# A change to a kernel

A Trainium2 kernel in raw Bass. Each change is traced through the code before it is run; then its result is given, and at the end why.

## The inputs

From the reference program:

~~~python
D_MODEL = 1024
BATCH = 1
SEQ = 512
DEPTH = 2
DEC_BATCH = 8
DEC_SEQ = 1
PAST_LEN = 1024
PAGE_SIZE = 128
HEAD_DIM = 64
ROT_DIM = HEAD_DIM // 4
ROPE_THETA = 500000.0
NSA_HEADS = 8
NSA_GROUPS = 2
NSA_HPG = NSA_HEADS // NSA_GROUPS
CMP_STRIDE = 16
CMP_BLOCK = 2 * CMP_STRIDE
SEL_BLOCK = 64
TOP_N = 16
WINDOW = 512
SB_HEADS = 4
FOX_HEADS = 4
FORGET_BIAS_INIT = 3.0
Q_BLOCK = 128
NSA_W = NSA_HEADS * HEAD_DIM
NSA_KV_W = NSA_GROUPS * HEAD_DIM
SB_W = SB_HEADS * HEAD_DIM
FOX_W = FOX_HEADS * HEAD_DIM
N_IN = NSA_W + 6 * NSA_KV_W + 3 * NSA_HEADS + 3 * SB_W + 3 * FOX_W + FOX_HEADS + 3 * D_MODEL
D_FF = ((8 * D_MODEL + 3 * 256 - 1) // (3 * 256)) * 256
SEL_FORCE_SCORE = 1.0e4
NEG_INF = -1.0e30
RMS_EPS = 1e-6
kernel_name = 'nsa_stickbreak_fox_hybrid_step'
~~~

The reference program's inputs, by name, type and shape:

~~~text
x_prompt: float32 [1, 512, 1024]
x_sample: float32 [8, 1, 1024]
cache_nsa_cmp_kv: float32 [2, 80, 128, 2, 2, 64]
cache_nsa_sel_kv: float32 [2, 80, 128, 2, 2, 64]
cache_sb_kv: float32 [2, 80, 128, 2, 4, 64]
cache_fox_kv: float32 [2, 80, 128, 2, 4, 64]
cache_fox_logf: float32 [2, 80, 128, 4]
state_nsa_win_kv: float32 [2, 8, 512, 2, 2, 64]
page_table: int32 [8, 8]
norm_mix_g: float32 [2, 1024]
norm_ffn_g: float32 [2, 1024]
norm_final_g: float32 [1024]
w_in: float32 [2, 1024, 5916]
b_forget: float32 [2, 4]
cmp_pos: float32 [2, 32, 64]
w_cmp_k: float32 [2, 2048, 64]
w_cmp_v: float32 [2, 2048, 64]
w_up_nsa: float32 [2, 512, 1024]
w_up_sb: float32 [2, 256, 1024]
w_up_fox: float32 [2, 256, 1024]
w_out: float32 [2, 1024, 1024]
w_ffn_gate: float32 [2, 1024, 2816]
w_ffn_up: float32 [2, 1024, 2816]
w_ffn_down: float32 [2, 2816, 1024]
~~~

## The kernel

This version passes the check below. Parts that the changes do not touch are left out, as marked.

~~~python
import concourse.bass as bass
from concourse import mybir
from contextlib import ExitStack
import numpy as np
P = 128
D = 1024
KD = D // P
SEQ, NS = 512, 8
T = SEQ + NS
H2 = T // 2
TT = SEQ // P
DEPTH = 2
PAST, PAGE = 1024, 128
NPG = PAST // PAGE
NPOOL = NS * NPG * 5 // 4
DH = 64
G = 2
STRIDE, CBLK = 16, 32
NCP = SEQ // STRIDE - 1
# ... lines 20 to 25 left out
NEG = -1.0e30
EPS = 1e-6
SCALE = DH ** -0.5
CMPK, CMPV, SELK, SELV, WINK, WINV, SBQ, SBK, SBV, FXQ, FXK, FXV = 4, 5, 6, 7, 8, 9, 10, 12, 14, 16, 18, 20
NT = 22
# ... lines 31 to 36 stand in the diff
CONST, _c = {}, 0
for _n, _w in (("ident", P), ("rot", P), ("upper", P), ("ones", 7 * P), ("later", P), ("nupper", P),
               ("nones", P), ("cos", T), ("sin", T), ("group", 64), ("row8", 8), ("row4", 8), ("mine", 8),
               ("blk", NBLK - 2), ("onehot", 4 * P), ("cmp01", TT * 32),
               ("mcausal", P), ("mstrict", P), ("mcmp", TT * 32)):
# ... lines 42 to 49 left out
RING = 3
# ... lines 51 to 57 left out
USLOTS = 6
# ... lines 59 to 95 left out
        self.first, self.last = [x[0] for x in ends], [x[-1] for x in ends]
# ... lines 97 to 100 left out
        self.before = {e: held[i - 4] for i, e in enumerate(held) if i >= 4}
# ... lines 102 to 159 left out
def u_dmas(u):
    return {"cmp": 4, "selk": 8, "selv": 8, "wink": 1, "winv": 1}.get(u[0], 4)
def layer_counts():
    items = len(ITEMS)
    ksteps = CMPT + len(TURNS)
# ... lines 165 to 171 stand in the diff
             pt_ev_a=MOVED_A[-1], pt_ev_d=MOVED_D[-1], pv_done=2 * len(SOFT), o_ev=8,
             sbz_ps=4, sb_ln=4, sb_sp=4, sbc_ps=4, sb_w=4, sb_pv=4,
             smm_a=NSTEP, smm_b=NSTEP,
             sc_ps=1, sc_nm=1, sc_exp=1, sc_p=1, pg_ps=1, drop=1, snew=3, s_ev=4, s_nm=3, s_exp=3, s_p=3,
             zt_ps=1, z_abs=1, z_sp=1, zc_ps=1, z_w=1, z_sum=1, dg=3,
# ... lines 177 to 181 left out
def build(nc, A, out):
    f32, bf16, i32 = mybir.dt.float32, mybir.dt.bfloat16, mybir.dt.int32
    ALU, ACT, AX = mybir.AluOpType, mybir.ActivationFunctionType, mybir.AxisListType
    PER = layer_counts()
    ctx = ExitStack()
    with ctx:
        def sb(name, shape, dt=f32):
            return ctx.enter_context(nc.sbuf_tensor(name, shape, dt))
        xT = sb("xT", [P, KD, T])
        hT = sb("hT", [P, KD, T])
        PT = sb("PT", [P, NT, T])
        ring = sb("ring", [P, RING, 4096])
# ... lines 194 to 205 left out
        gsmp = sb("gsmp", [NS, 28])
        lfn = sb("lfn", [P, TT, 4])
        lft = sb("lft", [P, TT, 4])
        lfs = sb("lfs", [NS, 4])
        lfst = sb("lfst", [NS, 4])
        g64 = sb("g64", [64, 3])
        l32 = sb("l32", [32, 1])
        bfb = sb("bfb", [P, DEPTH, 4])
        gam = sb("gam", [P, 2 * DEPTH + 1, KD])
        ncum = sb("ncum", [4, SEQ])
# ... lines 216 to 219 left out
        LF = sb("LF", [P, NPG, NS, 4])
# ... lines 221 to 223 left out
        vnew = sb("vnew", [NS, len(NATV), P])
# ... lines 225 to 227 left out
        pgt = sb("pgt", [1, NS * NPG], i32)
# ... lines 229 to 231 left out
        posL = sb("posL", [P, STRIDE])
        bfl = sb("bfl", [P, 4])
        ps = ctx.enter_context(nc.psum_tensor("ps", [P, 8, 512], f32))
        def ar(at, *shape):
            n = int(np.prod(shape))
            v = arena[:, at:at + n]
            if len(shape) == 1:
                return v
            names = "abcd"[:len(shape)]
            return v.rearrange(f"p ({' '.join(names)}) -> p {' '.join(names)}", **dict(zip(names, shape)))
# ... lines 242 to 248 stand in the diff
        WC = [ring[:, 0, 1024 * j:1024 * (j + 1)].rearrange("p (m e) -> p m e", m=STRIDE) for j in range(2)]
        PTb = ring[:, 0, :].rearrange("p (a b c) -> p a b c", a=2, b=TT)
        Pb = ring[:, 2, 0:2048].rearrange("p (a b c) -> p a b c", a=2, b=2)
        spb = [ring[:, 0, i * 1280:(i + 1) * 1280] for i in range(2)]
        wb = [ring[:, 0, 2560:3840], ar(2080, 1280)]
        Z = [ps[:, b:b + 3, :].rearrange("p b c -> p (b c)") for b in (0, 4)]
        ZSET = (0, 0, 0, 1)
        SS, PTs, SW, PTw = ar(0, 1025), ar(1028, NPG, 64), ar(1544, 513), ar(2060, 4, 64)
        SF, PTf = ar(2320, 1025), ar(3348, NPG, 32)
        za, zsp, zw = ar(3604, 256), ar(3860, 256), ar(4116, NPG, 32)
        acc = ar(0, 256)
        ZS = arena[64:96, 0:1024]
        LFP = ar(4880, 512)[0:NS * NPG]
        KT = [ar(5396, 2, 512), ar(2320, 2, 512)]
        dg = ar(4372, 3, 64)[0:64]
        DM, pcT, t17 = ar(4564, 160)[0:NS], ar(4724, 64)[0:64], ar(4788, 4, 20)[0:64]
        UP = ar(0, 12, T)
        FT = ar(0, 7, H2)
# ... lines 267 to 297 left out
        cum_fwd = cst[:, o0:o0 + 4 * P]
        o1 = CONST["ones"][0]
        cum_bwd = cst[:, o1:o1 + 8 * P]
        sems = {}
# ... lines 302 to 321 left out
        def at(eng, name, l, n):
            assert n >= 1, name
            return count(eng, l, PER[name], n + CREDIT.get(name, 0) + BASE.get(name, 0))
        def apart(eng):
            value = regs[eng.engine]["value"]
            eng.reg_add(value, value, 1)
            eng.reg_mul(value, value, 2)
# ... lines 329 to 378 left out
        def _(sp):
# ... lines 380 to 382 left out
            dma(xnat[:, 0:TT], A["x_prompt"][0].rearrange("(t p) d -> p t d", p=P)).then_inc(sems["const_in"], 16)
            dma(xnat[0:NS, TT], A["x_sample"].rearrange("b s d -> (b s) d")).then_inc(sems["const_in"], 16)
# ... lines 385 to 393 left out
            def load_chunk(l, n):
                ch = CHUNKS[n]
                m = (n - RING) % NCH
                if n == BEHIND:
                    sp.wait_ge(sems["pt_ps"], at(sp, "pt_ps", Layer(0), PER["pt_ps"]))
# ... lines 399 to 401 left out
                slot, sem = ring[:, n % RING, :], sems[f"w{n % RING}"]
                w_in = A["w_in"][l].rearrange("(k p) n -> p k n", p=P)
                def put(at, k, cols, src):
                    dma(slot[:, at:at + k * cols].rearrange("p (k n) -> p k n", k=k), src).then_inc(sem, 16)
                if ch == ("in", 0):
                    for g in range(G):
                        for t in range(4):
                            dst = slot.rearrange("p (k t g d) -> p k t g d", k=KD, g=G, d=DH)[:, :, t, g, :]
                            dma(dst, w_in[:, :, g * 256 + t * DH:g * 256 + (t + 1) * DH]).then_inc(sem, 16)
# ... lines 411 to 423 left out
                elif ch[0] == "up":
                    cs = slice(ch[1] * 512, ch[1] * 512 + 512)
                    for g in range(G):
                        dst = slot[g * DH:(g + 1) * DH, 0:2048].rearrange("d (t n) -> d t n", t=4)
                        src = A["w_up_nsa"][l].rearrange("(g t d) n -> g d t n", g=G, t=4)[g][:, :, cs]
                        dma(dst, src).then_inc(sem, 16)
                    dst = slot[:, 2048:3072].rearrange("p (k n) -> p k n", k=2)
                    dma(dst, A["w_up_sb"][l].rearrange("(k p) n -> p k n", p=P)[:, :, cs]).then_inc(sem, 16)
                    dst = slot[:, 3072:4096].rearrange("p (k n) -> p k n", k=2)
                    dma(dst, A["w_up_fox"][l].rearrange("(k p) n -> p k n", p=P)[:, :, cs]).then_inc(sem, 16)
# ... lines 434 to 443 left out
            def load_unit(l, n):
                kind, b, h = UNITS[n]
                m = n - USLOTS
                src = unit_read[m] if m >= 0 else unit_read[last_in[n % USLOTS]]
# ... lines 448 to 463 left out
                def free():
                    sp.wait_ge(sems[src[0]], at(sp, src[0], Layer(0 if m >= 0 else -1), src[1]))
                if kind == "fxk" and h == 1:
# ... lines 467 to 469 left out
                    for i in range(b * NPG, (b + 1) * NPG):
                        pg = page(i) if i > b * NPG else first
                        dma(LFP[i:i + 1, :], rows("cache_fox_logf")[bass.ds(l * NPOOL + pg, 1)]).then_inc(sems["lf_in"], 16)
# ... lines 473 to 509 left out
        def _(pe):
# ... lines 511 to 513 left out
            for name in ("p_6", "p_4", "v_sel", "v_fox", "v_sb"):
                pe.sem_inc(sems[name], PER[name])
            pe.wait_ge(sems["const_in"], 16 * 11)
            for k in range(KD):
# ... lines 518 to 521 left out
                for t in range(TT):
                    tp(ps[:, 2 * (k % 2), t * P:(t + 1) * P], xnat[:, t, k * P:(k + 1) * P], P)
                tp(ps[:, 2 * (k % 2) + 1, 0:NS], xnat[0:NS, TT, k * P:(k + 1) * P], NS).then_inc(sems["xt_ps"], 1)
# ... lines 525 to 533 left out
                mm(ps[:, bank, 0:H2], C("ones")[:, 0:P], sq[:, sums.place[sums.last[h]]], start=False, stop=True).then_inc(sems["sum_ps"], 1)
            def tile(b, pairs, before=lambda k: None):
                n = len(pairs)
                for k, (w, a) in enumerate(pairs):
                    before(k)
# ... lines 539 to 544 stand in the diff
                    if i in ROPE:
                        r = ROPE.index(i)
                        if r >= 1:
                            pe.wait_ge(sems["rope_done"], at(pe, "rope_done", l, r))
                        if i == WINK:
                            pe.wait_ge(sems["gate_ev"], at(pe, "gate_ev", l, 1))
                        mm(ps[:, 4, 0:H2], rot, PT[:, i, 0:H2], start=True, stop=True)
                        mm(ps[:, 5, 0:H2], rot, PT[:, i, H2:T], start=True, stop=True).then_inc(sems["rot_ps"], 1)
                def nat(i):
                    if i not in NAT:
                        return
                    n = NAT.index(i)
                    if i in ROPE:
                        pe.wait_ge(sems["rope_done"], at(pe, "rope_done", l, ROPE.index(i) + 1))
                    if n >= 2:
                        pe.wait_ge(sems["nat_ev"], at(pe, "nat_ev", l, n - 1))
                    for t in range(TT):
                        last = tp(ps[:, 6 + n % 2, t * P:(t + 1) * P], PT[:, i, t * P:(t + 1) * P], P)
                    last.then_inc(sems["nat_ps"], 1)
                for i in range(NT):
# ... lines 565 to 567 left out
                    if i >= 2:
                        pe.wait_ge(sems["proj_ev"], at(pe, "proj_ev", l, i - 1))
# ... lines 570 to 572 left out
                    for t in (1, 0) if i == 0 else ():
                        for m in range(2):
# ... lines 575 to 580 left out
                            elif m == 0:
# ... lines 582 to 584 left out
                    if i == WINV:
                        pe.wait_ge(sems["rope_done"], at(pe, "rope_done", l, ROPE.index(WINK)))
                        for t in range(TT):
                            for k in range(KD):
                                mm(ps[:, 5, 264 + 28 * t:292 + 28 * t], hT[:, k, t * P:(t + 1) * P], w[:, k, 256:284], start=k == 0, stop=k == KD - 1)
                        for k in range(KD):
                            last = mm(ps[0:NS, 4, 264:292], hT[:, k, SEQ:T], w[:, k, 256:284], start=k == 0, stop=k == KD - 1)
                        last.then_inc(sems["gate_ps"], 1)
                    if i >= 1:
                        post(i - 1)
# ... lines 595 to 620 stand in the diff
                            for j in range(2):
                                last = tp(ps[:, 6 + step % 2, (2 * a + j) * P:(2 * a + j + 1) * P], s[:, j, a, kv * P:(kv + 1) * P], P)
                        last.then_inc(sems["kt_ps"], 1)
                def compressed(q, kv):
                    pe.wait_ge(sems["kt_ev"], at(pe, "kt_ev", l, 8 * q + 4 * kv + 4))
                    pe.wait_ge(sems["kt_ea"], at(pe, "kt_ea", l, 8 * q + 4 * kv + 4))
                    if q:
                        pe.wait_ge(sems["cs_ev"], at(pe, "cs_ev", l, 2 * q + kv - 1))
                    else:
                        if kv == 0:
                            weights_in(pe, l, ("cmp", 0))
                            pe.wait_ge(sems["cum_ev"], at(pe, "cum_ev", l, 1))
                        pe.wait_ge(sems["kc_own"], at(pe, "kc_own", l, kv + 1))
                    n = W_POS + 1 if q == 0 else W_OWN - 1
                    for m in range(STRIDE):
                        for g in range(G):
                            last = mm(ps[g * DH:(g + 1) * DH, 4 + kv, 0:n], WC[kv][:, m, :], KC[:, kv, g, m % 8, m // 8:m // 8 + n],
# ... lines 638 to 642 left out
                for q in range(4):
                    compressed(q, 0)
                    if q < 3:
                        turned(q + 1, 0)
                    compressed(q, 1)
                    if q < 3:
# ... lines 649 to 654 stand in the diff
                        pe.wait_ge(sems["cvs_ev"], at(pe, "cvs_ev", l, 1))
                    apart(pe)
                    for i in range(2):
                        bb = 2 * (q % 2) + i
                        last = tp(ps[0:NCS, 0, bb * P:(bb + 1) * P], cvT[:, i, :], P)
# ... lines 660 to 664 left out
            def scores(l, n):
# ... lines 666 to 671 left out
                for hh in range(2):
                    r = slice(hh * DH, (hh + 1) * DH)
                    kt = {"sel": SELK, "win": WINK}.get(br) or FXK + idx - 4
                    k = ckP[r, 0, 0:NCP] if br == "cmp" else PT[r, kt, 0:w]
                    mm(ps[:, hh, 0:w], PT[r, qt, i * P:(i + 1) * P], k, start=True, stop=True, skip_group_check=True)
# ... lines 677 to 704 left out
            def values(l, u):
# ... lines 706 to 783 left out
            def turn_s(l, n):
                u, j = TURNS[n]
                if u[0] == "lf":
                    pe.wait_ge(sems["lf_in"], at(pe, "lf_in", l, PER["lf_in"]))
# ... lines 788 to 827 left out
            def score_s(l, i):
# ... lines 829 to 838 left out
                mm(ps[lo, bank, :], qa, KT[0][:, i % 2, :], start=first, stop=True, skip_group_check=True).then_inc(sems["smm_a"], 1)
                mm(ps[hi, bank, :], qb, KT[1][:, i % 2, :], start=first, stop=True, skip_group_check=True).then_inc(sems["smm_b"], 1)
# ... lines 841 to 904 left out
            def attend(l):
                pe.wait_ge(sems["cum_ev"], at(pe, "cum_ev", l, 1))
                pe.wait_ge(sems["cvt_ev"], at(pe, "cvt_ev", l, 1))
                pe.wait_ge(sems["cvs_ev"], at(pe, "cvs_ev", l, 2))
                pe.wait_ge(sems["q_ev"], at(pe, "q_ev", l, 1))
# ... lines 910 to 1084 left out
            for k in range(KD):
# ... lines 1086 to 1090 left out
                tp(ps[0:NS, 3 + 2 * (k % 2), 0:P], hT[:, k, SEQ:T], P).then_inc(sems["y_ps"], 1)
        @block.scalar
        def _(act):
            fn = nc.scalar.activation
            act.wait_ge(sems["const_ok"], 1)
            def norm(l, w):
                sums = SQUARES[w]
                fn(root[:, :], epsb[:, :], ACT.Sqrt)
                def square(e):
                    t, h, name, n = HALVES[w][e]
                    act.wait_ge(sems[name], at(act, name, l, n) if w else count(act, l, PER[name], n))
                    if e in sums.before:
                        act.wait_ge(sems["sq_used"], at(act, "sq_used", l, 12 * w + sums.nth[sums.before[e]]))
                    fn(sq[:, sums.place[e]] if e in sums.place else sqsum[:, h], xT[:, t, h * H2:(h + 1) * H2], ACT.Square).then_inc(sems["sq_ready"], 1)
                def take_root(n, h):
                    act.wait_ge(sems["sum_ps"], at(act, "sum_ps", l, 2 * w + n))
                    fn(rs[:, h], ps[:, 6 * w + h, 0:H2], ACT.Sqrt, bias=epsb[:, 0:1], scale=1.0 / D).then_inc(sems["rs_ready"], 1)
# ... lines 1108 to 1112 left out
            def project(l):
                rows = lambda a: a.rearrange("p (t c) -> p t c", t=TT)
                names = {CMPK: ("cmp", 0), CMPV: ("cmp", P), SELK: ("sel", 0), SELV: ("sel", P), WINK: ("win", 0), WINV: ("win", P),
                         SBK: ("sb", 0), SBK + 1: ("sb", P), SBV: ("sb", 256), SBV + 1: ("sb", 256 + P),
                         FXK: ("fox", 0), FXK + 1: ("fox", P), FXV: ("fox", 256), FXV + 1: ("fox", 256 + P)}
                def store(n):
                    t = NAT[n]
                    act.wait_ge(sems["nat_ev"], at(act, "nat_ev", l, n + 1))
# ... lines 1121 to 1127 stand in the diff
                    else:
                        dst = out["s_" + name].rearrange("l b s k h d -> l (b s) (k h d)")[dl[0]]
                    act.dma_start(dst, natS[0:NS, n:n + w, :].rearrange("p a b -> p (a b)")).then_inc(sems["out_dma"], 16)
                def gates():
                    act.wait_ge(sems["gate_ev"], at(act, "gate_ev", l, 1))
                    fn(gnat[:, :, 0:24], gnat[:, :, 0:24], ACT.Sigmoid)
                    fn(gsmp[:, 0:24], gsmp[:, 0:24], ACT.Sigmoid).then_inc(sems["gate_sig"], 1)
                    fn(lft[:, :, :], lfn[:, :, :], ACT.Abs)
                    fn(lfst[:, :], lfs[:, :], ACT.Abs).then_inc(sems["lf_abs"], 1)
                    act.wait_ge(sems["lf_abs"], at(act, "lf_abs", l, 1))
                    link(fn(lft[:, :, :], lft[:, :, :], ACT.Exp, scale=-1.0))
                    link(fn(lfst[:, :], lfst[:, :], ACT.Exp, scale=-1.0))
                    fn(lft[:, :, :], lft[:, :, :], ACT.Ln, bias=1.0)
                    fn(lfst[:, :], lfst[:, :], ACT.Ln, bias=1.0).then_inc(sems["lf_ln"], 1)
                stored = 0
                for i in range(NT):
                    act.wait_ge(sems["proj_ps"], at(act, "proj_ps", l, i + 1))
                    fn(half(PT[:, i, :]), pair(2 * (i % 2)), ACT.Copy, scale=SCALE if i in QTILES else 1.0).then_inc(sems["proj_ev"], 1)
                    while stored < len(NAT) and NAT[stored] <= i - 4:
                        store(stored)
                        stored += 1
                    if i == 14:
                        gates()
# ... lines 1151 to 1178 stand in the diff
                        for a in range(2):
# ... lines 1180 to 1188 stand in the diff
                ins.then_inc(sems["act_chain"], 1)
                act.wait_ge(sems["act_chain"], count(act, layer[0], ACT_CHAIN, acts[0]))
            def exponentials(l, n):
                u, i = ITEMS[n]
                w = NCP if SOFT[u][1] == "cmp" else (i + 1) * P
# ... lines 1194 to 1196 left out
                for hh in range(2):
                    fn(Pb[:, n % 2, hh, 0:w], ps[:, hh, 0:w], ACT.Exp, bias=nm[:, n % 2, hh:hh + 1], accum_out=sm[:, n % 2, hh:hh + 1]
                       ).then_inc(sems["exp_done"], 1)
            def turn(l, n, hh):
# ... lines 1201 to 1207 left out
                fn(to, source, ACT.Copy).then_inc(sems["pt_ev_a"], 1)
            def values(l, u):
                idx, br = SOFT[u]
                if br in ("win", "fox"):
                    act.wait_ge(sems["pv_done"], at(act, "pv_done", l, 2 * u + 2))
                    fn(PT[:, idx if idx < 4 else FXQ + idx - 4, 0:SEQ], ps[:, 3, :], ACT.Copy).then_inc(sems["o_ev"], 1)
            def stick(l, hd):
# ... lines 1215 to 1220 left out
                fn(zt, zt, ACT.Ln, bias=1.0).then_inc(sems["sb_ln"], 1)
            def behind(l, hd):
# ... lines 1223 to 1225 left out
                fn(wb[ZSET[hd]], Z[ZSET[hd]][:, 0:1280], ACT.Exp).then_inc(sems["sb_w"], 1)
            def stick_v(l, hd):
                if hd % 2:
                    act.wait_ge(sems["sb_pv"], at(act, "sb_pv", l, hd + 1))
                    fn(PT[:, SBQ + hd // 2, 0:SEQ], ps[:, 3, :], ACT.Copy).then_inc(sems["o_ev"], 1)
            def sc(l, part):
                if part == 0:
                    act.wait_ge(sems["sc_nm"], at(act, "sc_nm", l, 1))
                    fn(pc[:, 0:NCS], ps[0:64, 5, 64:64 + NCS], ACT.Exp, bias=s1[:, 0:1], accum_out=s1[:, 1:2]).then_inc(sems["sc_exp"], 1)
            def soft(l, i):
                S, rows = ((SS, 64), (SW, 64), (SF, 32))[i]
                act.wait_ge(sems["s_nm"], at(act, "s_nm", l, i + 1))
                fn(S[0:rows], S[0:rows], ACT.Exp, bias=s1[0:rows, 4 + 4 * i:5 + 4 * i], accum_out=s1[0:rows, 5 + 4 * i:6 + 4 * i]).then_inc(sems["s_exp"], 1)
            def zs(l, part):
                if part == 1:
# ... lines 1241 to 1243 left out
                    fn(za, za, ACT.Ln, bias=1.0).then_inc(sems["z_abs"], 1)
                elif part == 3:
                    act.wait_ge(sems["z_sum"], at(act, "z_sum", l, 1))
                    fn(zw[:, :, :].rearrange("p j c -> p (j c)"), za, ACT.Exp).then_inc(sems["z_w"], 1)
# ... lines 1248 to 1251 left out
            def merge(l):
                for hf in range(2):
                    for m in range(12 if hf else 4):
# ... lines 1255 to 1257 left out
                        fn(half(UP[:, m if hf else 4 + m, :]), pair(2 * ((m + 3 * hf) % 4)), ACT.Copy).then_inc(sems["mt_ev"], 1)
                    for br in range(3):
                        i = 3 * hf + br
                        def copies(name, made, f, t):
                            for q in range(2):
# ... lines 1263 to 1265 left out
                                fn(MG[:, q, f, t * H2:(t + 1) * H2], ps[:, 3 * q, 0:H2], ACT.Copy).then_inc(sems[made], 1)
                        def sigmoid(name, f, t):
                            for q in range(2):
                                to = MG[:, q, f, t * H2:(t + 1) * H2]
                                act.wait_ge(sems[name], at(act, name, l, 2 * i + q + 1))
                                fn(to, ps[:, 3 * q, 0:H2] if name == "f_21" else to, ACT.Sigmoid).then_inc(sems["sig"], 1)
# ... lines 1272 to 1278 left out
            def ffn(l):
                def copies(name, j, made, m):
                    for q in range(2):
                        act.wait_ge(sems[name], at(act, name, l, (0 if name in ("d_11", "d_12") else 2 * NOUT) + 2 * (NMG + j) + q + 1))
                        fn(FT[:, (m, (4, 5, None, 6)[m])[q]], ps[:, 3 * q, 0:H2], ACT.Copy).then_inc(sems[made], 1)
                def silu(name, j, m):
                    act.wait_ge(sems[name], at(act, name, l, (0 if name in ("d_11", "d_12") else 2 * NOUT) + 2 * (NMG + j) + 1))
                    fn(FT[:, m], ps[:, 0, 0:H2] if name == "f_21" else FT[:, m], ACT.Silu).then_inc(sems["silu"], 1)
# ... lines 1287 to 1294 left out
                    silu("f_21", j, 2)
                    silu("d_12", j, 1)
            norm(0, 0)
            act.wait_ge(sems["init_z"], 2)
# ... lines 1299 to 1306 stand in the diff
                ffn(l)
                norm(l.next, 0)
            assert acts[0] == ACT_CHAIN, acts
            act.wait_ge(sems["y_ev"], KD)
            act.dma_start(out["y_prompt"][0].rearrange("(t p) d -> p t d", p=P), PT[:, 0:8, :].rearrange("p a b -> p (a b)")[:, 0:4096]
                          .rearrange("p (t d) -> p t d", t=TT)).then_inc(sems["y_dma"], 16)
            act.dma_start(out["y_sample"].rearrange("b s d -> (b s) d"), PT[0:NS, 8:10, :].rearrange("p a b -> p (a b)")[:, 0:D]).then_inc(sems["y_dma"], 16)
            act.wait_ge(sems["y_dma"], 32)
            act.wait_ge(sems["out_dma"], DEPTH * PER["out_dma"])
        @block.gpsimd
# ... lines 1317 to 1322 stand in the diff
                    w = NCP if br == "cmp" else (i + 1) * P
                    for hh in range(2):
                        p, one = Pb[:, b, hh, 0:w], rr[:, b, hh:hh + 1]
                        pool.wait_ge(sems["rr_ready"], at(pool, "rr_ready", l, 2 * n + hh + 1))
                        apart(pool)
                        if br == "fox":
                            last = nc.gpsimd.tensor_scalar(p, p, one, None, ALU.mult)
                        else:
                            c = (idx + 4 * hh) * 3 + ("cmp", "sel", "win").index(br)
                            last = nc.gpsimd.tensor_scalar(p, p, one, gnat[:, i, c:c + 1], ALU.mult, ALU.mult)
# ... lines 1333 to 1335 left out
                for i, ch in enumerate([("mg", hf, br) for hf in range(2) for br in range(3)] + [("out", hf) for hf in range(2)]):
                    w = weights_in(pool, l, ch).rearrange("p (k q n) -> p k q n", k=KD, q=2)
                    for q in range(2):
# ... lines 1339 to 1349 left out
                        tt(a21, a11, a21, ALU.subtract).then_inc(sems["w_sum"], 1)
                        tt(s2, s1, a11, ALU.subtract).then_inc(sems["w_sum"], 1)
# ... lines 1352 to 1356 left out
                        tt(s4, a12, s2, ALU.subtract).then_inc(sems["w_sum"], 1)
                pool.wait_ge(sems["f_12"], at(pool, "f_12", l, 2 * (NMG + NOUT)))
                apart(pool)
                for j in range(NF // 2):
                    w = weights_in(pool, l, ("ffn", j)).rearrange("p (q k n) -> p q k n", q=2, k=KD)
                    for q in range(2):
# ... lines 1363 to 1369 left out
                        tt(s3, a11, a21, ALU.subtract).then_inc(sems["w_sum"], 1)
                        pool.wait_ge(sems["w_sum"], at(pool, "w_sum", l, 8 * (NMG + NOUT) + 4 * g + 1))
                        apart(pool)
                        tt(s2, s1, a11, ALU.subtract).then_inc(sems["w_sum"], 1)
                        pool.wait_ge(sems["w_sum"], at(pool, "w_sum", l, 8 * (NMG + NOUT) + 4 * g + 3))
                        apart(pool)
                        tt(s4, a12, s2, ALU.subtract).then_inc(sems["w_sum"], 1)
                for n in range(4):
# ... lines 1378 to 1385 left out
                    tt(DS[1], a11, a21, ALU.subtract).then_inc(sems["dw_sum"], 1)
                    pool.wait_ge(sems["dw_sum"], at(pool, "dw_sum", l, 4 * n + 1))
                    apart(pool)
                    tt(DS[2], DS[0], a11, ALU.subtract).then_inc(sems["dw_sum"], 1)
                    pool.wait_ge(sems["dw_sum"], at(pool, "dw_sum", l, 4 * n + 3))
                    apart(pool)
                    tt(DS[3], a12, DS[2], ALU.subtract).then_inc(sems["dw_sum"], 1)
        @block.vector
        def _(dve):
# ... lines 1395 to 1421 left out
            for k in range(KD):
                dve.wait_ge(sems["xt_ps"], k + 1)
                v.tensor_copy(xT[:, k, 0:SEQ], ps[:, 2 * (k % 2), :]).then_inc(sems["x_upd" if k % 2 else "r_2"], 1)
                v.tensor_copy(xT[:, k, SEQ:T], ps[:, 2 * (k % 2) + 1, 0:NS]).then_inc(sems["r_d" if k % 2 else "x_upd"], 1)
# ... lines 1426 to 1428 left out
            def norm(l, w, g, early=lambda: None, amid=lambda: None):
                for n, t in enumerate((0, 1) if w else (1, 0)):
                    dve.wait_ge(sems["rs_ready"], at(dve, "rs_ready", l, 2 * w + n + 1))
                    own(v.reciprocal(ps[:, 6 + t, 0:H2], rs[:, t]), "rinv_ok", l, 2 * w + n + 1)
                    for k in range(KD):
                        to = slice(t * H2, (t + 1) * H2)
                        v.scalar_tensor_tensor(hT[:, k, to], xT[:, k, to], g(k), ps[:, 6 + t, 0:H2], ALU.mult, ALU.mult).then_inc(sems["h_ready"], 1)
# ... lines 1436 to 1439 left out
            def project(l):
                def rope(i):
                    r = ROPE.index(i)
                    dve.wait_ge(sems["proj_ev"], at(dve, "proj_ev", l, i + 1))
                    dve.wait_ge(sems["rot_ps"], at(dve, "rot_ps", l, r + 1))
                    v.tensor_tensor(half(ropet), pair(4), half(C("sin")), ALU.mult)
                    link(v.tensor_tensor(PT[:, i, :], PT[:, i, :], C("cos"), ALU.mult))
                    v.tensor_tensor(PT[:, i, :], PT[:, i, :], ropet, ALU.add).then_inc(sems["rope_done"], 1)
                def nat(i):
                    n = NAT.index(i)
                    dve.wait_ge(sems["nat_ps"], at(dve, "nat_ps", l, n + 1))
                    dst = vnat[:, NATV.index(i), :, :].rearrange("p t c -> p (t c)") if i in NATV else knat[:, NATK.index(i), :]
                    v.tensor_copy(dst, ps[:, 6 + n % 2, :]).then_inc(sems["nat_ev"], 1)
                for i in range(NT + 2):
                    if i == WINK:
                        dve.wait_ge(sems["gate_ps"], at(dve, "gate_ps", l, 1))
                        v.tensor_copy(gnat[:, :, :], ps[:, 5, 264:264 + 28 * TT].rearrange("p (t c) -> p t c", t=TT))
                        link(v.tensor_copy(gsmp[:, :], ps[0:NS, 4, 264:292]))
                        b = bfl[:, :]
                        v.tensor_tensor(lfn[:, :, :], gnat[:, :, 24:28], b.rearrange("p (a h) -> p a h", a=1).broadcast_to([P, TT, 4]), ALU.add)
                        v.tensor_tensor(lfs[:, :], gsmp[:, 24:28], b[0:NS, :], ALU.add).then_inc(sems["gate_ev"], 1)
                    if i < NT and i in ROPE:
# ... lines 1462 to 1467 stand in the diff
                    last = v.tensor_copy(natS[0:NS, n:n + w, :].rearrange("p a b -> p (a b)"), ps[0:NS, n // 4, 0:w * P])
                last.then_inc(sems["new_ev"], 1)
# ... lines 1470 to 1479 stand in the diff
                    for t in range(4):
                        v.tensor_copy(dst[:, g * 4 + t:g * 4 + t + 72 * 7 + 1:72], PT[r, t, SEQ:T])
                    for f in range(2):
                        c = 2 * f + g
# ... lines 1484 to 1494 stand in the diff
                        for a in range(2):
                            last = v.tensor_copy(KC[a * DH:(a + 1) * DH, kv, 0, :, u * 32:(u + 1) * 32],
                                                 ps[0:DH, 6 + step % 2, a * 256:(a + 1) * 256].rearrange("p (n m) -> p m n", m=8))
                        last.then_inc(sems["kt_ev"], 1)
                def compressed(q, kv):
                    dve.wait_ge(sems["cs_ps"], at(dve, "cs_ps", l, 2 * (2 * q + kv + 1)))
                    if q == 0:
                        link(v.tensor_copy(cbias[:, kv:kv + 1], ps[:, 4 + kv, W_POS:W_POS + 1]))
                        last = v.tensor_scalar(ckP[:, kv, 0:NCP], ps[:, 4 + kv, W_OWN:W_OWN + NCP], cbias[:, kv:kv + 1], None, ALU.add)
                        if kv:
                            last.then_inc(sems["ck_ev"], 1)
                    v.tensor_scalar(cvT[:, :, :] if kv else ckT[:, 2 * q:2 * q + 2, :],
                                    ps[:, 4 + kv, 0:W_OWN].rearrange("p (b n) -> p b n", b=2)[:, :, 0:NCS], cbias[:, kv:kv + 1], None, ALU.add
# ... lines 1508 to 1513 stand in the diff
                        turned(q + 1, 0)
                    compressed(q, 1)
                    if q < 3:
                        turned(q + 1, 1)
                    if q == 0:
                        dve.wait_ge(sems["cvt_ps"], at(dve, "cvt_ps", l, 1))
                        v.tensor_copy(cvP[0:NCP, :], ps[0:NCP, 1, 0:P]).then_inc(sems["cvt_ev"], 1)
                    if q % 2:
                        dve.wait_ge(sems["cvs_ps"], at(dve, "cvs_ps", l, q // 2 + 1))
                        v.tensor_copy(cvS[:, 2 * q - 2:2 * q + 2, :].rearrange("p b n -> p (b n)"), ps[0:NCS, 0, :]).then_inc(sems["cvs_ev"], 1)
# ... lines 1524 to 1560 left out
            def sc(l, part):
# ... lines 1562 to 1564 left out
                elif part == 1:
# ... lines 1566 to 1568 left out
                    v.tensor_scalar(pc[:, 0:NCS], pc[:, 0:NCS], s1[:, 2:3], None, ALU.mult).then_inc(sems["sc_p"], 1)
# ... lines 1570 to 1620 left out
            def weigh_s(l, i):
# ... lines 1622 to 1628 left out
                v.tensor_scalar(dg[0:rows, i, 0:rows], ident[0:rows, 0:rows], S[0:rows, n:n + 1], None, ALU.mult).then_inc(sems["dg"], 1)
            def zs(l, part):
                if part == 0:
                    v.tensor_copy(ZS, ps[32:64, 6:8, :].rearrange("p a c -> p (a c)")).then_inc(sems["s_ev"], 1)
                elif part == 2:
                    dve.wait_ge(sems["z_abs"], at(dve, "z_abs", l, 1))
                    own(v.scalar_tensor_tensor(zsp, ps[:, 7, 0:256], 0.0, za, ALU.max, ALU.add), "z_sp", l, 1)
                elif part == 3:
# ... lines 1637 to 1639 left out
            def value_s(l, b, h):
# ... lines 1641 to 1644 left out
                for rows, c0, w, new in ((slice(0, 64), P * (b // 4), P, b % 4 == 0), (slice(64, 128), 0, 256, b == 0)):
                    o, mine, to = ps[rows, 4 + 3 * (b % 2), 0:w], C("mine")[rows, b:b + 1], acc[rows, c0:c0 + w]
                    if new:
                        last = v.tensor_scalar(to, o, mine, None, ALU.mult)
                    else:
                        last = v.scalar_tensor_tensor(to, o, mine, to, ALU.mult, ALU.add)
# ... lines 1651 to 1656 stand in the diff
            def so(l):
                dve.wait_ge(sems["so_ps"], at(dve, "so_ps", l, 1))
                for g in range(G):
                    r = slice(g * DH, (g + 1) * DH)
                    for t in range(4):
                        v.tensor_copy(PT[r, t, SEQ:T], ps[r, 6, g * 4 + t:g * 4 + t + 57:8])
                    for f in range(2):
                        v.tensor_copy(PT[r, FXQ + f, SEQ:T], ps[r, 6, 64 + f * 16 + g:64 + f * 16 + g + 15:2])
                        last = v.tensor_copy(PT[r, SBQ + f, SEQ:T], ps[r, 6, 96 + f * 16 + g:96 + f * 16 + g + 15:2])
                last.then_inc(sems["so_ev"], 1)
            def sums(l, base, x, t):
                own(v.tensor_tensor(t[0], x(1), x(0), ALU.subtract), "t_sum", l, base + 1)
                later_sums(l, base, x, t)
            def later_sums(l, base, x, t):
                v.tensor_tensor(t[1], x(3), t[0], ALU.subtract).then_inc(sems["t_sum"], 1)
                own(v.tensor_tensor(t[2], x(3), x(1), ALU.subtract), "t_sum", l, base + 3)
                v.tensor_tensor(t[3], x(2), t[1], ALU.subtract).then_inc(sems["t_sum"], 1)
            def merge(l):
                sums(l, 0, quarter, MT)
                a, b, d = ([ps[:, 3 * q + i, 0:H2] for q in range(2)] for i in range(3))
                for hf in range(2):
                    for br in range(3):
# ... lines 1679 to 1685 left out
                        def mult(f):
                            for q in range(2):
# ... lines 1688 to 1695 left out
                                if br == 0:
                                    v.tensor_tensor(u, sg, up, ALU.mult).then_inc(sems["mul"], 1)
# ... lines 1698 to 1743 left out
            def first_sum(l):
                dve.wait_ge(sems["h_ready"], at(dve, "h_ready", l, 3 * KD + KD // 2))
                v.tensor_tensor(BT[0], quarter(1), quarter(0), ALU.subtract).then_inc(sems["t_sum"], 1)
            def ffn(l):
# ... lines 1748 to 1750 left out
                for j in range(NF // 2):
                    a, b, d = ([ps[:, 3 * q + i, 0:H2] for q in range(2)] for i in range(3))
                    c11, c12, c22 = ((FT[:, i], FT[:, i2]) for i, i2 in ((0, 4), (1, 5), (3, 6)))
                    def mult(m, other, name):
# ... lines 1755 to 1757 left out
                        v.tensor_tensor(PT[:, 2 * j + m // 2, m % 2 * H2:(m % 2 + 1) * H2], FT[:, m], other, ALU.mult).then_inc(sems["hid"], 1)
# ... lines 1759 to 1772 left out
                    if j <= NK // 2:
                        dve.wait_ge(sems["hid"], at(dve, "hid", l, 4 * (j + 1)))
                        k = slice(2 * j, min(2 * j + 2, NK))
                        v.tensor_tensor(D1[:, k], hidden(1)[:, k], hidden(0)[:, k], ALU.subtract).then_inc(sems["t1_down"], 1)
                    if j >= NK // 2:
# ... lines 1778 to 1784 left out
                        v.tensor_tensor(hidden(1)[:, k], hidden(3)[:, k], hidden(1)[:, k], ALU.subtract).then_inc(sems["t23_down"], 1)
# ... lines 1786 to 1788 left out
                v.tensor_tensor(D4[:, 7:11], hidden(2)[:, 7:11], by_k(ar(5200, 4 * H2)), ALU.subtract).then_inc(sems["t4_down"], 1)
# ... lines 1790 to 1901 left out
~~~

## The check

Each version is built for the chip and then run in the instruction-level simulator with its race detector on. The run must end, and the outputs must be finite and agree with the reference within bounds. A version can fail by a data race, a semaphore race, a deadlock, NaN or inf, wrong values, a read of memory that it has not written, or a refusal by the build. The simulator fills memory that was never written with NaN and refuses most reads of bytes that still belong to an earlier tile.

## Change 1, to the kernel above

~~~diff
--- before.py
+++ after.py
@@ -31,6 +31,7 @@
 QTILES = (0, 1, 2, 3, SBQ, SBQ + 1, FXQ, FXQ + 1)
 ROPE = (0, 1, 2, 3, CMPK, SELK, WINK)
 NAT = (CMPK, CMPV, SELK, SELV, WINK, WINV, SBK, SBK + 1, SBV, SBV + 1, FXK, FXK + 1, FXV, FXV + 1)
+EARLY, LATE = NAT.index(SBK) + 1, NAT.index(FXK + 1) + 1
 STORED = (("cmp", 0, 2), ("sel", 2, 2), ("win", 4, 2), ("sb", 6, 4), ("fox", 10, 4))
 NATV = (SELV, WINV, SBV, SBV + 1, FXV, FXV + 1)
 NATK = tuple(t for t in NAT if t not in NATV)
@@ -165,7 +166,7 @@
     c = dict(sq_ready=32, sq_used=24, sum_ps=4, rs_ready=4, rinv_ok=4, x_11=4, h_ready=4 * KD, x_upd=2 * KD,
              proj_ps=NT, proj_ev=NT, rot_ps=len(ROPE), rope_done=len(ROPE), nat_ps=len(NAT), nat_ev=len(NAT),
              new_ps=1, new_ev=1, gate_ps=1, gate_ev=1, gate_sig=1, lf_abs=1, lf_ln=1, lf_done=1, cum_ps=1, cum_ev=1,
-             sig_dma=32, lf_in=16 * NS * NPG, out_dma=16 * (len(NAT) + len(STORED) + 2), q_ev=1, new_ready=1,
+             sig_dma=32, lf_in=16 * NS * NPG, early_dma=16 * EARLY, kc_part=12, key_dma=16 * (LATE - EARLY), out_dma=16 * (len(NAT) - LATE + len(STORED) + 2), q_ev=1, new_ready=1,
              kc_own=2, ck_ev=1, cvt_ps=1, cvt_ev=1,
              kt_ps=ksteps, kt_ev=ksteps, kt_ea=CMPT, cs_ps=16, cs_ev=8, cvs_ps=2, cvs_ev=2,
              s_ps=items, nm_ready=items, exp_done=2 * items, rr_ready=2 * items, p_scaled=2 * items, pt_ps=2 * items,
@@ -242,7 +243,8 @@
         posn = ar(5120, DEPTH, P)[0:STRIDE]
         xnat = PT[:, :, :].rearrange("p a b -> p (a b)")[:, 0:(TT + 1) * D].rearrange("p (t d) -> p t d", d=D)
         sq, rs, sqsum = ar(0, 4, H2), ar(2 * T, 2, H2), ar(3 * T, 2, H2)
-        ropet, knat, natS = ar(0, T), ar(T, len(NATV) + 2, TT * P), ar(T + 7 * 512 + 512, len(NAT), P)
+        ropet, knat = ar(0, T), ar(T, len(NATV) + 2, TT * P)
+        natS = ring[:, 0, 2048:2048 + len(NAT) * P].rearrange("p (a b) -> p a b", b=P)
         KC = arena[:, 0:4 * 8 * 162].rearrange("p (v g m n) -> p v g m n", v=2, g=G, m=8)
         W_OWN, W_POS = 2 * PAST // STRIDE, (2 * PAST + SEQ) // STRIDE
         cvT = ar(5184, 2, NCS)
@@ -539,6 +541,11 @@
                     mm(ps[:, b, 0:H2], w, a[:, 0:H2], start=k == 0, stop=k == n - 1)
                     last = mm(ps[:, b + 1, 0:H2], w, a[:, H2:T], start=k == 0, stop=k == n - 1)
                 return last
+            def cumulate(l):
+                pe.wait_ge(sems["lf_done"], at(pe, "lf_done", l, 1))
+                for t in range(TT):
+                    last = mm(ps[0:4, 4, t * P:SEQ], lfn[:, t, :], cum_fwd[:, 0:SEQ - t * P], start=t == 0, stop=True, skip_group_check=True)
+                last.then_inc(sems["cum_ps"], 1)
             def project(l):
                 def post(i):
                     pe.wait_ge(sems["proj_ev"], at(pe, "proj_ev", l, i + 1))
@@ -595,26 +602,21 @@
                     if i >= 2:
                         nat(i - 2)
                 post(NT - 1)
+                cumulate(l)
                 nat(NT - 2)
                 nat(NT - 1)
                 for n, i in enumerate(NAT):
                     last = tp(ps[0:NS, n // 4, n % 4 * P:(n % 4 + 1) * P], PT[:, i, SEQ:T], P)
                 last.then_inc(sems["new_ps"], 1)
-            def cumulate(l):
-                pe.wait_ge(sems["nat_ev"], at(pe, "nat_ev", l, len(NAT)))
-                pe.wait_ge(sems["new_ev"], at(pe, "new_ev", l, 1))
-                pe.wait_ge(sems["lf_done"], at(pe, "lf_done", l, 1))
-                for t in range(TT):
-                    last = mm(ps[0:4, 4, t * P:SEQ], lfn[:, t, :], cum_fwd[:, 0:SEQ - t * P], start=t == 0, stop=True, skip_group_check=True)
-                last.then_inc(sems["cum_ps"], 1)
             def compress(l):
-                cumulate(l)
                 def turned(q, kv):
                     for u in range(4):
                         b, h = 2 * q + u // 2, u % 2
                         step = 8 * q + 4 * kv + u
                         s = unit_in(pe, l, ("cmp", b, h)).rearrange("p (j a c) -> p j a c", j=2, a=2)
-                        if step >= 2:
+                        if step < 2:
+                            pe.wait_ge(sems["nat_ev"], at(pe, "nat_ev", l, len(NAT) - 1 + step))
+                        else:
                             pe.wait_ge(sems["kt_ev"], at(pe, "kt_ev", l, step - 1))
                             pe.wait_ge(sems["kt_ea"], at(pe, "kt_ea", l, step - 1))
                         for a in range(2):
@@ -649,6 +651,7 @@
                         turned(q + 1, 1)
                     pe.wait_ge(sems["cs_ev"], at(pe, "cs_ev", l, 2 * q + 2))
                     if q == 0:
+                        pe.wait_ge(sems["new_ev"], at(pe, "new_ev", l, 1))
                         pe.wait_ge(sems["ck_ev"], at(pe, "ck_ev", l, 1))
                         tp(ps[0:NCP, 1, 0:P], ckP[:, 1, 0:NCP], P).then_inc(sems["cvt_ps"], 1)
                     if q == 2:
@@ -1121,7 +1124,7 @@
                     src = vnat[:, NATV.index(t), :, :] if t in NATV else rows(knat[:, NATK.index(t), :])
                     name, c0 = names[t]
                     dst = out["p_" + name].rearrange("l a (t p) k h d -> (l a) p t (k h d)", p=P)[dl[0]][:, :, c0:c0 + P]
-                    act.dma_start(dst, src).then_inc(sems["out_dma"], 16)
+                    act.dma_start(dst, src).then_inc(sems["early_dma" if n < EARLY else "key_dma" if n < LATE else "out_dma"], 16)
                 def store_new(name, n, w):
                     if name == "win":
                         dst = out["s_win"].rearrange("l b r k h d -> l b r (k h d)")[dl[0]][:, WIN - 1, :]
@@ -1151,28 +1154,12 @@
                 while stored < len(NAT):
                     store(stored)
                     stored += 1
-                act.wait_ge(sems["new_ev"], at(act, "new_ev", l, 1))
-                for name, n, w in STORED:
-                    store_new(name, n, w)
-                act.wait_ge(sems["lf_done"], at(act, "lf_done", l, 1))
-                with nc.allow_non_contiguous_dma(reason="gates and log-forget values: a few kilobytes"):
-                    act.dma_start(out["p_logf"].rearrange("l a (t p) h -> (l a) p t h", p=P)[dl[0]], lfn[:, :, :]).then_inc(sems["out_dma"], 16)
-                    act.dma_start(out["s_logf"].rearrange("l b s h -> l (b s) h")[dl[0]], lfs[:, :]).then_inc(sems["out_dma"], 16)
-                    act.wait_ge(sems["gate_sig"], at(act, "gate_sig", l, 1))
-                    act.dma_start(g64[:, :], gsmp[:, 0:24]).then_inc(sems["sig_dma"], 16)
-                    act.dma_start(l32[:, :], lfs[:, :]).then_inc(sems["sig_dma"], 16)
-                act.wait_ge(sems["sig_dma"], at(act, "sig_dma", l, 32))
-                act.wait_ge(sems["out_dma"], at(act, "out_dma", l, PER["out_dma"]))
-                act.sem_inc(sems["new_ready"], 1)
-                for kv in range(2):
-                    for g in range(G):
-                        for a in range(2):
-                            fn(KC[a * DH:(a + 1) * DH, kv, g, :, W_OWN:W_POS],
-                               PT[g * DH:(g + 1) * DH, CMPK + kv, 0:SEQ].rearrange("p (n m a) -> p a m n", m=8, a=2)[:, a], ACT.Copy)
-                        last = fn(KC[:, kv, g, :, W_POS:W_POS + 2], posL[:, :].rearrange("p (n m) -> p m n", m=8), ACT.Copy)
-                    last.then_inc(sems["kc_own"], 1)
-            def compress(l):
+                return store_new
+            def compress(l, store_new):
                 def turned(q, kv):
+                    if q == 0:
+                        name = ("early_dma", "key_dma")[kv]
+                        act.wait_ge(sems[name], at(act, name, l, PER[name]))
                     for u in range(4):
                         step = 8 * q + 4 * kv + u
                         act.wait_ge(sems["kt_ps"], at(act, "kt_ps", l, step + 1))
@@ -1180,9 +1167,28 @@
                             last = fn(KC[a * DH:(a + 1) * DH, kv, 1, :, u * 32:(u + 1) * 32],
                                       ps[DH:P, 6 + step % 2, a * 256:(a + 1) * 256].rearrange("p (n m) -> p m n", m=8), ACT.Copy)
                         last.then_inc(sems["kt_ea"], 1)
+                def store_rows():
+                    act.wait_ge(sems["new_ev"], at(act, "new_ev", l, 1))
+                    for name, n, w in STORED:
+                        store_new(name, n, w)
+                def store_gates():
+                    act.wait_ge(sems["lf_done"], at(act, "lf_done", l, 1))
+                    with nc.allow_non_contiguous_dma(reason="gates and log-forget values: a few kilobytes"):
+                        act.dma_start(out["p_logf"].rearrange("l a (t p) h -> (l a) p t h", p=P)[dl[0]], lfn[:, :, :]).then_inc(sems["out_dma"], 16)
+                        act.dma_start(out["s_logf"].rearrange("l b s h -> l (b s) h")[dl[0]], lfs[:, :]).then_inc(sems["out_dma"], 16)
+                        act.wait_ge(sems["gate_sig"], at(act, "gate_sig", l, 1))
+                        act.dma_start(g64[:, :], gsmp[:, 0:24]).then_inc(sems["sig_dma"], 16)
+                        act.dma_start(l32[:, :], lfs[:, :]).then_inc(sems["sig_dma"], 16)
                 for q in range(4):
                     for kv in range(2):
                         turned(q, kv)
+                        if (q, kv) == (0, 1):
+                            store_rows()
+                        elif (q, kv) == (1, 0):
+                            store_gates()
+                act.wait_ge(sems["sig_dma"], at(act, "sig_dma", l, 32))
+                act.wait_ge(sems["out_dma"], at(act, "out_dma", l, PER["out_dma"]))
+                act.sem_inc(sems["new_ready"], 1)
             acts, layer, dl = [0], [0], [0]
             def link(ins):
                 acts[0] += 1
@@ -1299,8 +1305,7 @@
             with act.Fori(0, DEPTH) as i:
                 dl[0] = i
                 l = layer[0] = in_layers(act, i)
-                project(l)
-                compress(l)
+                compress(l, project(l))
                 attend(l)
                 merge(l)
                 norm(l, 1)
@@ -1317,6 +1322,23 @@
         def _(pool):
             with pool.Fori(0, DEPTH) as i0:
                 l = in_layers(pool, i0)
+                pool.wait_ge(sems["rope_done"], at(pool, "rope_done", l, ROPE.index(CMPK) + 1))
+                pool.wait_ge(sems["proj_ev"], at(pool, "proj_ev", l, CMPV + 1))
+                for kv in range(2):
+                    name = ("early_dma", "key_dma")[kv]
+                    pool.wait_ge(sems[name], at(pool, name, l, PER[name]))
+                    apart(pool)
+                    for g in range(G):
+                        for a in range(2):
+                            n = 6 * kv + 3 * g + a + 1
+                            nc.gpsimd.tensor_copy(KC[a * DH:(a + 1) * DH, kv, g, :, W_OWN:W_POS],
+                                                  PT[g * DH:(g + 1) * DH, CMPK + kv, 0:SEQ].rearrange("p (n m a) -> p a m n", m=8, a=2)[:, a]).then_inc(sems["kc_part"], 1)
+                            pool.wait_ge(sems["kc_part"], at(pool, "kc_part", l, n))
+                            apart(pool)
+                        nc.gpsimd.tensor_copy(KC[:, kv, g, :, W_POS:W_POS + 2], posL[:, :].rearrange("p (n m) -> p m n", m=8)).then_inc(sems["kc_part"], 1)
+                        pool.wait_ge(sems["kc_part"], at(pool, "kc_part", l, n + 1))
+                        apart(pool)
+                    pool.sem_inc(sems["kc_own"], 1)
                 for n, (u, i) in enumerate(ITEMS):
                     idx, br = SOFT[u]
                     b = n % 2
@@ -1462,6 +1484,14 @@
                         rope(i)
                     if i - 1 in NAT:
                         nat(i - 1)
+                    if i == 18:
+                        dve.wait_ge(sems["gate_ev"], at(dve, "gate_ev", l, 1))
+                        dve.wait_ge(sems["lf_ln"], at(dve, "lf_ln", l, 1))
+                        v.scalar_tensor_tensor(lfn[:, :, :], lfn[:, :, :], 0.0, lft[:, :, :], ALU.min, ALU.subtract)
+                        v.scalar_tensor_tensor(lfs[:, :], lfs[:, :], 0.0, lfst[:, :], ALU.min, ALU.subtract).then_inc(sems["lf_done"], 1)
+                dve.wait_ge(sems["cum_ps"], at(dve, "cum_ps", l, 1))
+                v.tensor_scalar(ncum[:, :], ps[0:4, 4, :], -1.0, None, ALU.mult).then_inc(sems["cum_ev"], 1)
+            def new_rows(l):
                 dve.wait_ge(sems["new_ps"], at(dve, "new_ps", l, 1))
                 for n in range(0, len(NAT), 4):
                     w = min(4, len(NAT) - n)
@@ -1470,10 +1500,6 @@
                 dve.wait_ge(sems["new_ev"], at(dve, "new_ev", l, 1))
                 for i, t in enumerate(NATV):
                     v.tensor_copy(vnew[:, i, :], natS[0:NS, NAT.index(t), :])
-                dve.wait_ge(sems["gate_ev"], at(dve, "gate_ev", l, 1))
-                dve.wait_ge(sems["lf_ln"], at(dve, "lf_ln", l, 1))
-                v.scalar_tensor_tensor(lfn[:, :, :], lfn[:, :, :], 0.0, lft[:, :, :], ALU.min, ALU.subtract)
-                v.scalar_tensor_tensor(lfs[:, :], lfs[:, :], 0.0, lfst[:, :], ALU.min, ALU.subtract).then_inc(sems["lf_done"], 1)
                 for g in range(G):
                     r = slice(g * DH, (g + 1) * DH)
                     dst = qn[r, :, :].rearrange("p b c -> p (b c)")
@@ -1484,11 +1510,11 @@
                         v.tensor_copy(qs[r, f, :, :].rearrange("p b c -> p (b c)")[:, c:c + 36 * 7 + 1:36], PT[r, SBQ + f, SEQ:T])
                         last = v.tensor_copy(qf[r, f, :, :].rearrange("p b c -> p (b c)")[:, c:c + 36 * 7 + 1:36], PT[r, FXQ + f, SEQ:T])
                 last.then_inc(sems["q_ev"], 1)
-                dve.wait_ge(sems["cum_ps"], at(dve, "cum_ps", l, 1))
-                v.tensor_scalar(ncum[:, :], ps[0:4, 4, :], -1.0, None, ALU.mult).then_inc(sems["cum_ev"], 1)
             def compress(l):
-                dve.wait_ge(sems["new_ready"], at(dve, "new_ready", l, 1))
                 def turned(q, kv):
+                    if q == 0:
+                        name = ("early_dma", "key_dma")[kv]
+                        dve.wait_ge(sems[name], at(dve, name, l, PER[name]))
                     for u in range(4):
                         step = 8 * q + 4 * kv + u
                         dve.wait_ge(sems["kt_ps"], at(dve, "kt_ps", l, step + 1))
@@ -1508,6 +1534,7 @@
                                     ).then_inc(sems["cs_ev"], 1)
                 turned(0, 0)
                 turned(0, 1)
+                new_rows(l)
                 for q in range(4):
                     compressed(q, 0)
                     if q < 3:
@@ -1651,6 +1678,7 @@
                 own(last, "acc_up", l, b + 1)
             def attend(l):
                 dve.wait_ge(sems["sig_dma"], at(dve, "sig_dma", l, 32))
+                dve.wait_ge(sems["new_ready"], at(dve, "new_ready", l, 1))
                 for part in PLAN:
                     {"scores": scores, "weigh": weigh, "turn": turn, "sp": sp, "up": up, "so": so, "sc": sc, "turn_s": turn_s, "soft": soft,
                      "weigh_s": weigh_s, "zs": zs, "value_s": value_s}.get(part[0], lambda *_: None)(l, *part[1:])
~~~

### Trace

1. The hunks in order.
- EARLY and LATE are added: EARLY = index(6)+1 = 7, LATE = 11+1 = 12.
- The counts gain `early_dma` (112), `kc_part` (12) and `key_dma` (80); `out_dma` shrinks to 144.
- `natS` moves from the arena to `ring[:, 0, 2048:3840]`.
- PE: `cumulate` (bank 4) moves into `project` and drops its `nat_ev` and `new_ev` waits. `turned` gains `nat_ev` waits for steps 0 and 1. A `new_ev` wait goes before the bank 1 transpose.
- ACT: stores are split over three semaphores. The row and gate stores, `sig_dma` and `new_ready` move into `compress`, and the KC own-column copies are removed.
- Pool: it now makes the own and position columns of KC and increments `kc_own`.
- DVE: `lf_done` moves to i == 18 and `cum_ev` to the end of `project`. `new_rows` runs after `turned(0, 1)`, and the `new_ready` wait moves to `attend`.

2. DMA counts. Stores n = 0..6 give 7·16 = 112 and n = 7..11 give 5·16 = 80. The rest is n = 12, 13, five STORED rows and two logf stores, 9·16 = 144. All three match. The waits on the two new semaphores ask for the full layer total, so partial completions of several DMAs on one semaphore cannot satisfy them; this agrees with what the Trainium skill's DMA page says about the full count.

3. Does KC overwrite `knat` before it is stored? KC is 4·8·162 = 5184 words: kv 0 is 0..2592, kv 1 is 2592..5184. `knat` starts at 520 in steps of 512: CMPK 520, CMPV 1032, SELK 1544, WINK 2056, SBK 2568..3080, SBK+1 3080, FXK 3592, FXK+1 4104..4616. kv 0 touches CMPK to SBK, NAT places 0, 1, 2, 4 and 6, all below 7. kv 1 touches SBK (place 6), SBK+1 (7), FXK (10) and FXK+1 (11), all below 12. ACT, DVE and Pool each wait `early_dma` before kv 0 and `key_dma` before kv 1, so SBK's tail is covered for kv 1 as well. The boundary is exact.

4. `ropet` at 0..520 lies under kv 0. Its last reader is rope(WINK) on DVE, before nat(SBK), whose `nat_ev` precedes store 6 and so `early_dma`. Ordered for ACT and Pool.

5. PSUM banks 6 and 7 at the seam. `nat` uses bank 6 + n % 2, so n = 12 is in bank 6 and n = 13 in bank 7. Step 0 waits for `nat_ev` 13, which means n = 0..12 were copied; step 1 waits for 14. Steps 2 and on wait `kt_ev` and `kt_ea` of step-1, which frees the bank used two steps before.

6. Bank 4 for the early `cumulate`. Earlier readers are the rope copies up to WINK and the gate copy at i == 8, all on DVE before `lf_done` at i == 18. PE waits `lf_done`. The next bank 4 writer is `compressed(0, 0)`, behind `cum_ev`, which the `ncum` copy increments.

7. Banks 0 to 3. The new-row transposes follow `post(NT - 1)`, which waits `proj_ev` 22, so ACT has left these banks. Their reader is now later, in `new_rows`. What does PE write there meanwhile? `turned` writes 6 and 7, `compressed` writes 4 and 5, and the bank 1 transpose is behind the added `new_ev` wait. The bank 0 `tp` of `cvT` follows it in the queue, after q == 0's wait. Closed.

8. `natS` in ring slot 0. WC takes 0..2048 of the slot, `natS` takes 14·128 = 1792 words up to 3840. The earlier input chunk there is read by projection matmuls, which precede `new_ps` on PE; the DVE copy waits `new_ps`. The load of the cmp chunk is in left-out lines, but its destination views end at 2048. Later writers of the slot in `attend` are `PTb`, `spb` and `wb`: DVE waits `new_ready` at the start of `attend`, and ACT itself waits `out_dma` in full at the end of `compress`. The `vnew` reads on DVE follow its `new_ev` wait.

9. Pool copies. Partition sets: n = 6kv + 3g + a + 1 gives 1, 2, then 3 for the position copy; g = 1 gives 4, 5, 6; kv = 1 gives 7..12, equal to PER. Each copy is waited for before the next, and `sem_inc(kc_own)` follows the last wait. `PT` CMPK is read behind `rope_done` 5 and CMPV behind `proj_ev` 6. All operands are SBUF, which Pool may touch, with start partitions 0 or 64; source and destination shapes are [64, 8, 32] and [128, 8, 2]. The output may be on other cores' partitions than the input. The Trainium skill asks for a semaphore wait between dependent Pool instructions across cores; no later Pool copy reads an earlier one's output, and waits are there anyway.

10. `posL`: its writer is in left-out lines. The Pool read comes behind `early_dma`, so behind DVE, PE and ACT work of this layer. A rewrite in the next layer lies behind `kc_own`, then PE's `cs_ps`, then DVE.

11. KC columns: ACT and DVE write 0..128 at g 1 and g 0, Pool writes 128..162. Disjoint; PE waits `kt_ev`, `kt_ea` and `kc_own` before the q == 0 reads.

12. Can the new order hang? DVE at i == 18 needs `lf_ln`; ACT issues it after tile 14, needing `gate_ev` from DVE at i == 8. PE in `cumulate` needs i == 18, which precedes nat(20) on DVE. DVE then takes nat(20) and nat(21), waits `cum_ps`, and PE has issued that. ACT's stores need `nat_ev` 14 only. `turned(0, *)` on both needs stores up to place 11. `new_rows` needs `new_ps`, issued before any `turned` on PE. ACT `store_rows` waits for `new_ev`, which DVE gives after `turned(0, 1)`, needing ACT only through stores already issued. `store_gates` needs finished work. No cycle.

13. Reuse in the next layer. `lfn`, `lfs`, `gsmp` and the last `vnat` tiles are DMA sources under `out_dma` or `sig_dma`; DVE waits `new_ready` and `sig_dma` in `attend`. The other `vnat` tiles are under the two early semaphores, which DVE also waits. `qn`, `qs` and `qf` are filled after `new_ps`, which implies `proj_ev` 22, and read behind `q_ev`.

14. The moved places close. The riskiest new access is the write of KC over `knat` while stores drain, closed by the `early_dma` and `key_dma` waits on all three writers; next is `natS` in the ring, closed by `new_ready`. What remains is left-out SP lines that might wait on a moved semaphore. The forecast is a pass.

Verdict before the run: it passes the check (chance of passing: 84 in 100).

### Result

The version passed the check. It also gave the right result on a Trainium2 chip.

## Why change 1 passed

A near version failed with a data race:

~~~text
RaceCondition: Serialization hazard (Pool instruction with Q7 core 0 writing SBUF partitions 64-79 then Pool instruction with Q7 core 4 writing SBUF partitions 64-79): the earlier instruction is Pool instruction #6 and engine Pool is only synchronized with Pool instructions through #4 when the current instruction issues; two Q7 cores both reading, or both writing, the same 16 SBUF partitions at the same time can corrupt data and hang the Pool engine (seen on trn2 hardware). Make the Pool engine wait for the earlier instruction's completion before it issues the current one.
Earlier instruction:
[cut]
~~~

From that version to this one:

~~~diff
--- before.py
+++ after.py
@@ -167,5 +167,5 @@
              proj_ps=NT, proj_ev=NT, rot_ps=len(ROPE), rope_done=len(ROPE), nat_ps=len(NAT), nat_ev=len(NAT),
              new_ps=1, new_ev=1, gate_ps=1, gate_ev=1, gate_sig=1, lf_abs=1, lf_ln=1, lf_done=1, cum_ps=1, cum_ev=1,
-             sig_dma=32, lf_in=16 * NS * NPG, early_dma=16 * EARLY, key_dma=16 * (LATE - EARLY), out_dma=16 * (len(NAT) - LATE + len(STORED) + 2), q_ev=1, new_ready=1,
+             sig_dma=32, lf_in=16 * NS * NPG, early_dma=16 * EARLY, kc_part=12, key_dma=16 * (LATE - EARLY), out_dma=16 * (len(NAT) - LATE + len(STORED) + 2), q_ev=1, new_ready=1,
              kc_own=2, ck_ev=1, cvt_ps=1, cvt_ev=1,
              kt_ps=ksteps, kt_ev=ksteps, kt_ea=CMPT, cs_ps=16, cs_ev=8, cvs_ps=2, cvs_ev=2,
@@ -1331,8 +1331,13 @@
                     for g in range(G):
                         for a in range(2):
+                            n = 6 * kv + 3 * g + a + 1
                             nc.gpsimd.tensor_copy(KC[a * DH:(a + 1) * DH, kv, g, :, W_OWN:W_POS],
-                                                  PT[g * DH:(g + 1) * DH, CMPK + kv, 0:SEQ].rearrange("p (n m a) -> p a m n", m=8, a=2)[:, a])
-                        last = nc.gpsimd.tensor_copy(KC[:, kv, g, :, W_POS:W_POS + 2], posL[:, :].rearrange("p (n m) -> p m n", m=8))
-                    last.then_inc(sems["kc_own"], 1)
+                                                  PT[g * DH:(g + 1) * DH, CMPK + kv, 0:SEQ].rearrange("p (n m a) -> p a m n", m=8, a=2)[:, a]).then_inc(sems["kc_part"], 1)
+                            pool.wait_ge(sems["kc_part"], at(pool, "kc_part", l, n))
+                            apart(pool)
+                        nc.gpsimd.tensor_copy(KC[:, kv, g, :, W_POS:W_POS + 2], posL[:, :].rearrange("p (n m) -> p m n", m=8)).then_inc(sems["kc_part"], 1)
+                        pool.wait_ge(sems["kc_part"], at(pool, "kc_part", l, n + 1))
+                        apart(pool)
+                    pool.sem_inc(sems["kc_own"], 1)
                 for n, (u, i) in enumerate(ITEMS):
                     idx, br = SOFT[u]
~~~

The easiest place to break is the run of KC copies that this change moves to Pool. The copy for `a = 1` writes `KC[a * DH:(a + 1) * DH, ...]`, which starts at partition 64. Cores are counted from the operand's start, so core 0 writes 64-79. The next copy, `KC[:, kv, g, :, W_POS:W_POS + 2]`, starts at 0, so core 4 writes 64-79. The columns differ (128..160 and 160..162), but two cores write the same 16 partitions.

The near version issued these copies back to back, with one increment per kv. Its message names core 0 then core 4, both writing 64-79. The printed part identifies the earlier instruction only as "Pool instruction #6". In the printed lines of this run of copies, only an `a = 1` copy and the position copy behind it fit those cores and partitions.

In this version each copy increments `kc_part`, and Pool waits for that count before the next: 1, 2, 3 for the first g, up to 12, which equals `kc_part=12`. The line `pool.wait_ge(sems["kc_part"], at(pool, "kc_part", l, n))` stands between the named pair. `pool.sem_inc(sems["kc_own"], 1)` comes after the last wait of each kv, so it still signals finished copies.

The deciding rule comes from the message: Pool must wait for the earlier instruction when different cores both read, or both write, the same 16 partitions. The DMA gates on `knat` hold separately: stores 0..6, then 7..11.

The trace in hindsight. The forecast was right. Step 9 decided the risky place, but only in part: it recounted the `kc_part` waits correctly, then called them extra, "and waits are there anyway". It tested only reads of an earlier output and never two cores writing the same 16 partitions, which is what the waits prevent.

Step 12 is false at "needing ACT only through stores already issued". PE's `turned` also waits `kt_ea` of step - 1, up to 6 before step 7, and ACT gives those in its own `turned`. They come before `store_rows`, so there is still no cycle.

Step 8 took the extent of the cmp load from `WC`; the load lines are left out. Steps 10 and 14 left the writer of `posL` and SP waits open; the pass shows no fault there.

To carry over. When copies move to Pool, count the Q7 cores from each operand's start partition and check that a completion wait separates neighbouring instructions in which different cores write, or read, the same 16 partitions, even if their columns are disjoint.
